# A change to a kernel

A Trainium2 kernel in raw Bass. Each change is traced through the code before it is run; then its result is given, and at the end why.

## The inputs

From the reference program:

~~~python
D_MODEL = 2048
BATCH = 1
SEQ = 256
DEPTH = 1
DEC_BATCH = 8
DEC_SEQ = 1
PAST_LEN = 2048
PAGE_SIZE = 128
D_MIX = D_MODEL
D_HGRN = D_MIX // 2
HGRN_DK = 128
HGRN_DV = 128
HGRN_HEADS = D_HGRN // HGRN_DV
D_FORGET = HGRN_HEADS * HGRN_DK
D_POOL = D_MIX - D_HGRN
POOL_WINDOWS = (2, 4, 8, 16)
N_POOL = len(POOL_WINDOWS)
D_PG = D_POOL // N_POOL
POOL_BUF = max(POOL_WINDOWS) - 1
D_IN = 2 * D_FORGET + 2 * D_HGRN + D_POOL
D_FF = -(-(8 * D_MODEL) // (3 * 256)) * 256
PLE_DIM = 256
CHUNK = 16
EPS = 1e-6
kernel_name = "hymba_hgrn2_multiscale_pool_decoder"
_drawn_inputs = setup_inputs
def setup_inputs(seed: int = 0) -> dict:
    key = jax.random.key(seed)
    ks = jax.random.split(key, 20)
    f32 = jnp.float32
    def nrm(k, shape, scale):
        return jax.random.normal(k, shape, f32) * scale
    def gain(k, shape):
        return 1.0 + 0.02 * jax.random.normal(k, shape, f32)
    return {
        'x_prompt': nrm(ks[0], (BATCH, SEQ, D_MODEL), 1.0),
        'x_sample': nrm(ks[1], (DEC_BATCH, DEC_SEQ, D_MODEL), 1.0),
        'state_hgrn': nrm(ks[2], (DEPTH, DEC_BATCH, HGRN_HEADS, HGRN_DK, HGRN_DV), 0.5),
        'state_pool': nrm(ks[3], (DEPTH, DEC_BATCH, POOL_BUF, D_POOL), 1.0),
        'p_prompt': nrm(ks[4], (DEPTH, BATCH, SEQ, PLE_DIM), 1.0),
        'p_sample': nrm(ks[5], (DEPTH, DEC_BATCH, DEC_SEQ, PLE_DIM), 1.0),
        'g_mix': gain(ks[6], (DEPTH, D_MODEL)),
        'w_in': nrm(ks[7], (DEPTH, D_MODEL, D_IN), D_MODEL ** -0.5),
        'lb_logits': nrm(ks[8], (DEPTH, D_FORGET), 0.5),
        'g_head': gain(ks[9], (DEPTH, HGRN_DV)),
        'w_pool': nrm(ks[10], (DEPTH, N_POOL, D_PG, D_PG), D_PG ** -0.5),
        'pool_scale': gain(ks[11], (DEPTH, D_POOL)),
        'w_out': nrm(ks[12], (DEPTH, D_MIX, D_MODEL), D_MIX ** -0.5),
        'g_ffn': gain(ks[13], (DEPTH, D_MODEL)),
        'w_gate_up': nrm(ks[14], (DEPTH, D_MODEL, 2 * D_FF), D_MODEL ** -0.5),
        'w_down': nrm(ks[15], (DEPTH, D_FF, D_MODEL), D_FF ** -0.5),
        'w_ple': nrm(ks[16], (DEPTH, PLE_DIM, D_MODEL), PLE_DIM ** -0.5),
        'g_ple': gain(ks[17], (DEPTH, D_MODEL)),
        'w_ple_gate': nrm(ks[18], (DEPTH, D_MODEL, D_MODEL), D_MODEL ** -0.5),
        'g_final': gain(ks[19], (D_MODEL,)),
    }
def setup_inputs(seed=0):
    import zlib
    import numpy as np
    out = dict(_drawn_inputs(seed))
    spreads = {}
    factors = {'g_head': 7.106, 'pool_scale': 5.444, 'g_ffn': 4.746, 'g_ple': 7.438, 'g_final': 2.91}
    for name, (base, spread) in spreads.items():
        noise = np.random.default_rng([zlib.crc32(name.encode()), seed]).standard_normal(out[name].shape)
        drawn = base * np.exp(spread * noise) if base else spread * noise
        out[name] = __import__('jax').numpy.asarray(drawn.astype(out[name].dtype))
    for name, factor in factors.items():
        out[name] = (out[name] * factor).astype(out[name].dtype)
    return out
~~~

## The kernel

This version passes the check below. Parts that the changes do not touch are left out, as marked.

~~~python
from contextlib import ExitStack
import numpy as np
import concourse.bass as bass
from concourse import mybir
ALU = mybir.AluOpType
ACT = mybir.ActivationFunctionType
F32 = mybir.dt.float32
F16 = mybir.dt.float16
U8 = mybir.dt.uint8
P = 128
D = 2048
KT = D // P
# ... lines 13 to 25 left out
LEVELS = 8
COLS = 512
BLOCK_KT = 2
TPG = COLS // P
# ... lines 30 to 43 left out
VEC_AT = {}
# ... lines 45 to 94 left out
for _ in range(OUT_GROUPS - 1):
    S_OUT_O.append(Stage(S_OUT_O[-1] if S_OUT_O else S_IN, 1, 4))
S_POOL = Stage(S_OUT_O[-1], 1, 2, closed=True)
S_OUT_O.append(Stage(S_POOL, 1, 4))
for _ in range(OUT_GROUPS):
    S_OUT_P.append(Stage(S_OUT_P[-1] if S_OUT_P else S_OUT_O[-1], 1, 4))
# ... lines 101 to 109 left out
IN_HALF = (0, 0, 0, 1, 1, 1, 0, 1, 0, 1)
IN_GATED = (0, 1, 3, 4, 6, 7)
# ... lines 112 to 180 left out
MASKS = P + 2 * (P - 2)
# ... lines 182 to 187 left out
def build(nc, io):
    with ExitStack() as ctx:
# ... lines 190 to 226 left out
        masks_f = big[:, 5 * D:5 * D + MASKS]
# ... lines 228 to 253 left out
        ident = sb("ident", [P, P])
        ones = sb("ones", [P, P])
        ident16 = sb("ident16", [P, P], F16)
        masks = sb("masks", [P, MASKS], U8)
# ... lines 258 to 295 left out
        id_in, c_in, v_in, p_in, buf_in = sem("id_in"), sem("c_in"), sem("v_in"), sem("p_in"), sem("buf_in")
# ... lines 297 to 301 left out
        x_blk_in, masks_ready, x_ready = sem("x_blk_in"), sem("masks_ready"), sem("x_ready")
# ... lines 303 to 329 left out
        w_in, w_out, w_ple, w_down, w_gate = (rows(io[n]) for n in ("w_in", "w_out", "w_ple", "w_down", "w_ple_gate"))
        w_gu = io["w_gate_up"].rearrange("o (k p) (s n) -> p (o k) s n", p=P, s=2)
        w_pool = io["w_pool"].rearrange("o g (k p) n -> p (o g) k n", p=P)
        block = ctx.enter_context(nc.Block())
        @block.sync
        def _(sp):
# ... lines 336 to 341 left out
                    dst = dst.rearrange("p (k s n) -> p k s n", k=BLOCK_KT, s=2)
                    for half in range(2):
                        sp.dma_start(dst[:, :, half, :], src[:, :, half, :]).then_inc(landed[s], 16)
                    return
                if len(src.shape) == 3:
                    dst = dst.rearrange("p (k n) -> p k n", k=src.shape[1])
                elif len(src.shape) == 4:
                    dst = dst.rearrange("p (g k n) -> p g k n", g=src.shape[1], k=src.shape[2])
                sp.dma_start(dst, src).then_inc(landed[s], 16)
            def std(w):
                return lambda i, j: w[:, 2 * j:2 * j + 2, bass.ds(i * COLS, COLS)]
            def one_tile(w):
                return lambda i, j: w[:, 8 * (j % 2):8 * (j % 2) + 8, (i * TPG + j // 2) * P:(i * TPG + j // 2 + 1) * P]
            def gate_up(i, j):
                return w_gu[:, 2 * j:2 * j + 2, :, bass.ds(i * 256, 256)]
            sp.dma_start(x_tok[:, 0, :], io["x_prompt"][0, 0:P, :]).then_inc(x_in[0], 16)
            sp.dma_start(x_tok[:, 1, :], io["x_prompt"][0, P:SEQ, :]).then_inc(x_in[1], 16)
            for i in range(S_IN.groups):
                for j in range(8):
                    load(S_IN, i, j, std(w_in)(IN_COLS[i], j), first=i == 0 and j < RAW_SLOTS)
            for i, st in enumerate(S_OUT_O):
                if i == OUT_GROUPS - 1:
                    for j in range(2):
                        load(S_POOL, 0, j, w_pool[:, 2 * j:2 * j + 2, :, :])
                for j in range(4):
                    load(st, 0, j, std(w_out)(i, j))
            for i, st in enumerate(S_OUT_P):
                for j in range(4):
                    load(st, 0, j, std(w_out)(i, 4 + j))
            for j in range(4):
                load(S_PLE, 0, j, w_ple[:, :, j * COLS:(j + 1) * COLS])
            with sp.Fori(0, S_FFN.groups) as i:
                for j in range(8):
                    load(S_FFN, i, j, gate_up(i, j))
            with sp.Fori(0, S_DOWN.groups) as i:
                for j in range(S_DOWN.bpg):
                    load(S_DOWN, i, j, std(w_down)(i, j))
            for j in range(8):
                load(S_GATE, 0, j, std(w_gate)(0, j))
            with sp.Fori(1, S_GATE.groups - 1) as i:
                for j in range(8):
                    load(S_GATE, i, j, std(w_gate)(i, j))
            for j in range(8):
                load(S_GATE, S_GATE.groups - 1, j, one_tile(w_gate)(S_GATE.groups - 1, j))
            for n, cols in enumerate((slice(0, Y_CUT), slice(Y_CUT, D))):
                sp.wait_ge(y_scaled_dve, n + 1)
                if n == 1:
                    sp.wait_ge(drained["dve"], drain_of("yp_3_0")[1])
                sp.dma_start(io["y_prompt"][0, 0:P, cols], y_tok[:, 0, cols]).then_inc(stored, 16)
            sp.wait_ge(y_scaled_dve, 3)
            sp.wait_ge(drained["act"], drain_of("yq_3")[1])
            sp.dma_start(io["y_sample"][:, 0, :].rearrange("b (c d) -> b c d", c=4), y_smp.rearrange("b (c d) -> b c d", c=4))\
                .then_inc(stored, 16)
            sp.wait_ge(stored, 16 * 5)
            sp.wait_ge(buf_stored, 16 * 3)
            sp.wait_ge(sf_out, 16 * QUADS)
            sp.wait_ge(state_out[0], 16 * PAIRS)
            sp.wait_ge(state_out[1], 16 * PAIRS)
        @block.gpsimd
        def _(pool):
            def load_state(h):
                pool.dma_start(state[:, h % 2, :, :], io["state_hgrn"][0, :, h, :, :].rearrange("b d v -> d b v"))\
                    .then_inc(state_in[h % 2], 16)
            for name, n in VEC_ROWS:
                at = VEC_AT[name][0]
                src = io[name].rearrange("a (k p) -> (a k) p", p=P) if name != "g_final" else \
# ... lines 408 to 414 stand in the diff
            pool.dma_start(ple_smp, io["p_sample"][0, :, 0, :]).then_inc(p_in, 16)
            pool.wait_ge(lo_done, 8)
            load_state(0)
            load_state(1)
            pool.wait_ge(drained["dve"], drain_of(f"n1_{KT - 1}")[1])
            pool.dma_start(buf_tok, io["state_pool"][0].rearrange("b j c -> (b j) c")).then_inc(buf_in, 16)
            pool.dma_start(io["new_pool_sample"][0, :, 0:POOL_BUF - 1, :], io["state_pool"][0, :, 1:POOL_BUF, :])\
                .then_inc(buf_stored, 16)
            nc.gpsimd.memset(scores[:, 0:2], 0.0)
            nc.gpsimd.memset(kv_wide[0], 0.0)
            for n in range(2):
                last = nc.gpsimd.memset(win[n][:, :, 0:WPAD], 0.0)
            last.then_inc(zero_ready, 1)
            pool.wait_ge(masks_ready, 1)
            def x_blocks(ns):
                for n in ns:
                    m, q = n // 4, n % 4
                    pool.wait_ge(lo_done, X_LOAD_AT + AHEAD + 2 * n // 3)
                    src = io["x_prompt"][0, 32 * m:32 * m + 32, :].rearrange("r (k q f) -> r k q f", q=4, f=32)
                    pool.dma_start(x_blk[32 * q:32 * q + 32, :, 32 * m:32 * m + 32], src[:, :, q, :]).then_inc(x_blk_in, 16)
            x_blocks(range(X_FIRST))
            for p in range(PAIRS):
                for h in (2 * p, 2 * p + 1):
                    pool.wait_ge(drained["dve"], drain_of(f"ou_{p}_3")[1])
                    pool.dma_start(io["new_hgrn_sample"][0, :, h, :, :].rearrange("b d v -> d b v"),
                                   state[:, h % 2, :, :]).then_inc(state_out[h % 2], 16)
                if p == 0:
                    x_blocks(range(X_FIRST, 4 * (SEQ // 32)))
                if p + 1 < PAIRS:
                    for h in (2 * p + 2, 2 * p + 3):
                        pool.wait_ge(s_lo_ready, h - 1)
                        pool.wait_ge(state_out[h % 2], 16 * (p + 1))
                        load_state(h)
                if p == 1:
                    pool.wait_ge(job_done, job_value("sb"))
                    nc.gpsimd.memset(kv_wide[1], 0.0).then_inc(zero_ready, 1)
            pool.wait_ge(drained["act"], drain_of("ut_1")[1])
            pool.dma_start(io["new_pool_prompt"][0, 0, :, :], u_last[0:POOL_BUF, :]).then_inc(buf_stored, 16)
            pool.dma_start(io["new_pool_sample"][0, :, POOL_BUF - 1, :], u_last[POOL_BUF:, :]).then_inc(buf_stored, 16)
            for k in range(1, KT, 2):
                pool.wait_ge(n_hi_ready, KT + k + 1)
                pool.wait_ge(xn_ready, X_SCALED + k + 1)
                nc.gpsimd.tensor_tensor(n_lo[:, k, :], ntmp(k), n_hi[:, k, :], ALU.subtract).then_inc(n_odd, 1)
        @block.scalar
        def _(act):
            def split(st, i, j):
                act.wait_ge(landed[st.raw_slot(j)], 16 * st.landed(i, j))
                b = st.block(i, j)
                if not (isinstance(b, int) and b < HL_SLOTS):
                    act.wait_ge(used, b - st.hl_before(i, j) + 1)
                nc.scalar.activation(hi[:, st.hl_slot(j), :], raw[:, st.raw_slot(j), :], ACT.Copy,
                                     scale=WSCALE).then_inc(hi_done, 1)
            def gates(st, i, ns, c, j=0, reuse=False):
                for n in ns:
                    if reuse:
                        act.wait_ge(acc_free, st.tile(i, n) - (TPG - 1))
                    wait_tile(act, st, i, n, j)
                    if st is S_IN and IN_KIND[i] == "f":
                        head, tail, smp = pieces(gate_t[:, n, :])
                        nc.scalar.activation(head, acc[:, n, 0:P], ACT.Sigmoid, scale=c)
                        nc.scalar.activation(backwards(tail), acc[:, n, P:SEQ], ACT.Sigmoid, scale=c)
                        nc.scalar.activation(smp, acc[:, n, SEQ:TOK], ACT.Sigmoid, scale=c).then_inc(gate_ready, 1)
                        continue
                    nc.scalar.activation(gate_t[:, n, :], acc[:, n, 0:TOK], ACT.Sigmoid, scale=c).then_inc(gate_ready, 1)
            def group(st, i, evac, nxt=None, between=None, done=AHEAD, late=0):
                for j in range(done, st.bpg):
# ... lines 481 to 494 left out
            act.dma_start(ident[:], io["c_ident"]).then_inc(id_in, 16)
            act.dma_start(x_smp, io["x_sample"][:, 0, :]).then_inc(x_in[2], 16)
# ... lines 497 to 543 left out
            def pack_keys(c, l):
                if l == 0:
                    act.wait_ge(acc_free, TPG * (3 * c + 2))
                    if c:
                        wait_job(f"lv_{c - 1}_{LEVELS - 2}")
# ... lines 549 to 557 left out
            def quad_part(c, r):
# ... lines 559 to 585 left out
                elif r == 22:
# ... lines 587 to 592 left out
                    act.dma_start(io["new_hgrn_prompt"][0, 0, 4 * c:4 * c + 4].rearrange("h d v -> d h v"), s_final[:])\
# ... lines 594 to 704 left out
            for n, cols in enumerate((slice(0, Y_CUT), slice(Y_CUT, Y_LATE))):
# ... lines 706 to 713 left out
                act.dma_start(io["y_prompt"][0, P:SEQ, cols], y_tok[:, 1, cols]).then_inc(stored, 16)
# ... lines 715 to 717 left out
        def _(dve):
            links = [0]
            stt, ts, tt = nc.vector.scalar_tensor_tensor, nc.vector.tensor_scalar, nc.vector.tensor_tensor
            def link(ins):
                if isinstance(ins, str):
                    dve.wait_ge(drained["dve"], drain_of(ins)[1])
                    return
                links[0] += 1
                ins.then_inc(chain, 1)
                dve.wait_ge(chain, links[0])
# ... lines 728 to 744 left out
            def newton(r, v, tmp):
                link(stt(tmp, r, -0.5, r, ALU.mult, ALU.mult))
                link(tt(tmp, tmp, v, ALU.mult))
                return stt(r, tmp, 1.5, r, ALU.add, ALU.mult)
            def token_rstd(name, n):
                ts(ss[:, 0:2], bank(name)[:, 0:2], 1.0 / D, EPS, ALU.mult, ALU.add)
                link(drain(ts(ss[0:NSAMP, 2:3], bank(name)[0:NSAMP, 2:3], 1.0 / D, EPS, ALU.mult, ALU.add), name))
# ... lines 752 to 754 left out
            def rstd_row(name, n):
                link(drain(ts(h_sq, bank(name)[:, 0:TOK], 1.0 / D, EPS, ALU.mult, ALU.add), name))
                nc.vector.reciprocal(rstd_bc, h_sq).then_inc(mean_ready, 1)
                dve.wait_ge(rstd_ready, n)
                return newton(rstd_bc, h_sq, tg32[:, 0, :])
            def drain(ins, name):
                ins.then_inc(drained["dve"], 1)
                return name
            def bank(name):
                return wrk[:, JOB[name] % JOB_BANKS, :]
            nc.vector.memset(idle16, 0.0).then_inc(idle_ready, 1)
            nc.vector.memset(ones[:], 1.0)
            nc.vector.memset(ss[:], 1.0)
            nc.vector.memset(ss10, 1.0).then_inc(const_ready, 1)
            dve.wait_ge(const_ready, 1)
            def half_squares(a):
                dve.wait_ge(x_in[a], 16)
                x = x_tok[:, a, HALF_D:]
                link(nc.vector.tensor_tensor_reduce(junk[:, HALF_D:], x, x, 1.0, 0.0, ALU.mult, ALU.add, sq_dve[:, a:a + 1]))
            half_squares(0)
            wait_job("xs")
            x_s = h_all[:, :, SEQ:TOK]
            link(drain(nc.vector.tensor_copy(x_s, bank("xs")[:, 0:KT * NSAMP].rearrange("p (k b) -> p k b", b=NSAMP)), "xs"))
            link(tt(xs_sq, x_s, x_s, ALU.mult))
            nc.vector.reduce_sum(xs_ssq, xs_sq.rearrange("p k b -> p b k"), axis=mybir.AxisListType.X).then_inc(xq_ready, 1)
            half_squares(1)
            wait_job("xq")
            drain(ts(ss10[:, 2:], bank("xq")[:, 0:NSAMP], 1.0 / D, EPS, ALU.mult, ALU.add), "xq")
            dve.wait_ge(sq_ready, 2)
            link(tt(ss10[:, 0:2], sq_act, sq_dve, ALU.add))
            link(ts(ss10[:, 0:2], ss10[:, 0:2], 1.0 / D, EPS, ALU.mult, ALU.add))
            dve.wait_ge(drained["dve"], drain_of("xq")[1])
            nc.vector.reciprocal(rs10, ss10).then_inc(mean_ready, 1)
            wait_job("vec")
            drain(nc.vector.tensor_copy(vec[:], bank("vec")[:, 0:NVEC]), "vec")
            dve.wait_ge(drained["dve"], drain_of("vec")[1])
            def v(name):
                at, n = VEC_AT[name]
                return vec[:, at:at + n]
            ts(gm8[:], v("g_mix"), NSCALE, None, ALU.mult).then_inc(const_ready, 1)
            dve.wait_ge(const_ready, 2)
            link(tt(xs_n, x_s, gm8[:].unsqueeze(2).to_broadcast([P, KT, NSAMP]), ALU.mult))
            dve.wait_ge(rstd_ready, 1)
            newton(rs10, ss10, nt10).then_inc(rs0_ready, 1)
            dve.wait_ge(rs0_ready, 1)
            def x_scaled(a, c):
                cols = slice(c * COLS, (c + 1) * COLS)
                ts(xn_tok[:, a, cols], x_tok[:, a, cols], rs10[:, a:a + 1], None, ALU.mult).then_inc(xn_ready, 1)
            def vectors():
                ts(gf8[:], v("g_ffn"), NSCALE, None, ALU.mult)
                ts(gh8[:], v("g_head"), NSCALE, None, ALU.mult)
                ts(ps8[:], v("pool_scale"), NSCALE * C_N, None, ALU.mult)
                tt(lbt[:, 0, :], v("lb_logits"), v("lb_logits"), ALU.subtract).then_inc(const_ready, 1)
            x_scaled(0, 0)
            tt(xs_n, xs_n, rs10[:, 2:].unsqueeze(1).to_broadcast([P, KT, NSAMP]), ALU.mult).then_inc(xs_ready, 1)
            split(S_IN, 0, 0)
            dve.wait_ge(ns_hi, 1)
            tt(n_lo[:, :, SEQ:TOK], xs_n, n_hi[:, :, SEQ:TOK], ALU.subtract).then_inc(ns_ready, 1)
            for k in range(KT):
                if k in EARLY_SPLITS:
                    split(S_IN, 0, EARLY_SPLITS.index(k) + 1)
                if k in (1, 3, 5):
                    x_scaled(0, k // 2 + 1)
                if k == VEC_K:
                    vectors()
                dve.wait_ge(n_hi_ready, k + 1)
                drain(stt(n_lo[:, k, 0:SEQ], bank(f"n1_{k}")[:, 0:SEQ], gm8[:, k:k + 1], n_hi[:, k, 0:SEQ],
# ... lines 822 to 830 stand in the diff
                link(ts(lbt[:, 3, :], lbt[:, 0, :], -1.0, 1.0, ALU.mult, ALU.add))
                link(ts(nomlb[:], lbt[:, 3, :], -1.0, None, ALU.mult))
            def ple_tokens():
                for k in range(2):
                    wait_job(f"pt_{k}")
                    link(ts(pt_hi[:, k, :], bank(f"pt_{k}")[:, 0:TOK], NSCALE, None, ALU.mult))
                    drain(stt(pt_lo[:, k, :], bank(f"pt_{k}")[:, 0:TOK], NSCALE, pt_hi[:, k, :],
                              ALU.mult, ALU.subtract), f"pt_{k}")
            def one(x, i, n=0):
                return x[:, bass.ds(i * TPG + n, 1)]
            def tile_of(x, i, n):
                return one(x, i, n).rearrange("p a t -> p (a t)")
            def evict_in(i):
                if i not in IN_GATED:
                    return
                gate0, at = IN_GATED.index(i) * TPG, TPG * IN_HALF[i]
                for n in range(TPG):
                    dve.wait_ge(gate_ready, gate0 + n + 1)
                    k = at + n
                    if IN_KIND[i] == "f":
                        ts(f_all[:, k, :], gate_t[:, n, :], lbt[:, 3, k:k + 1], lbt[:, 0, k:k + 1], ALU.mult, ALU.add)
                        ts(k_all[:, k, :], gate_t[:, n, :], nomlb[:, k:k + 1], lbt[:, 3, k:k + 1], ALU.mult, ALU.add)\
                            .then_inc(acc_free, 1)
                    elif IN_KIND[i] == "q":
                        head, tail, smp = pieces(q_all[:, k, :])
                        for dst, src, gate in zip((head, backwards(tail), smp), pieces(acc[:, n, :]), pieces(gate_t[:, n, :])):
                            last = stt(dst, src, C_N * QSCALE, gate, ALU.mult, ALU.mult)
                        last.then_inc(acc_free, 1)
                    else:
                        stt(sg_all[:, k, :], acc[:, n, 0:TOK], C_N, gate_t[:, n, :], ALU.mult, ALU.mult).then_inc(acc_free, 1)
            def halves(x, l):
                return x.rearrange("p h (n s k) -> p h n s k", s=2, k=1 << l)
            def level(c, l):
                hs, size = slice(4 * c, 4 * c + 4), 1 << l
                q, k, f = (halves(x[:, hs, 0:SEQ], l) for x in (q_all, k_all, f_all))
                wait_job(f"lv_{c}_{l}" if l < LEVELS - 1 else f"cr_{c}")
                dve.wait_ge(tot_ready, 7 * c + l)
                if l == LEVELS - 1:
                    shape = [P, 4, 1, size]
                    tt(k[:, :, :, 0], k[:, :, :, 0], f[:, :, :, 1, 0:1].to_broadcast(shape), ALU.mult).then_inc(lev_ready, 1)
                    return
                n = P // (2 * size)
                shape = [P, 4, n, size]
                for x, first in ((q, 1), (k, 0)):
                    for a in range(2):
                        at, own, other = slice(a * n, (a + 1) * n), first ^ a, 1 - (first ^ a)
                        last = tt(x[:, :, at, own], x[:, :, at, own], f[:, :, at, other, 0:1].to_broadcast(shape), ALU.mult)
                    last.then_inc(lev_ready, 1)
            def level_total(c, l):
                f = halves(f_all[:, 4 * c:4 * c + 4, 0:SEQ], l)
                dve.wait_ge(lev_ready, 16 * c + 2 * l + 3)
                tt(f[:, :, :, 0, 0], f[:, :, :, 0, 0], f[:, :, :, 1, 0], ALU.mult).then_inc(tot_ready, 1)
            def pair_states(p, bs):
                for h in range(2):
                    dve.wait_ge(state_in[h], 16 * (p + 1))
                for bb in bs:
                    name = f"ou_{p}_{bb}"
                    wait_job(name)
                    for n in range(4):
                        h, b = n // 2, 4 * (n % 2) + bb
                        s = state[:, h, b, :]
                        last = stt(s, s, f_all[:, 2 * p + h, SEQ + b:SEQ + b + 1], bank(name)[:, n * P:(n + 1) * P],
                                   ALU.mult, ALU.add)
                    drain(last, name)
            def sample_halves(c):
                hs, wide = slice(4 * c, 4 * c + 4), kv_wide[c]
# ... lines 897 to 899 left out
                link(ts(q16[:, hs, :, 0], q_s, Q_UP, None, ALU.mult))
# ... lines 901 to 904 left out
                link(nc.vector.tensor_copy(wide[1][:, :, :, 0:4:2], src[1]))
                tt(wide[0][:, :, :, 2:4], src[0], wide[0][:, :, :, 0:2], ALU.subtract)
                tt(wide[1][:, :, :, 1:4:2], src[1], wide[1][:, :, :, 0:4:2], ALU.subtract).then_inc(kv4_ready, 1)
            def take_diagonal(c):
# ... lines 909 to 912 left out
                for a in range(2):
                    wait_job(f"dg_{c}_{a}")
                    drain(nc.vector.copy_predicated(scores[:, a], masks[:, 0:P].unsqueeze(1).to_broadcast([P, 4, P]),
                                                    bank(f"dg_{c}_{a}").rearrange("p (h t) -> p h t", h=4)), f"dg_{c}_{a}")
            def take_scores(c, l):
# ... lines 918 to 920 left out
                if l == LEVELS - 2:
# ... lines 922 to 926 left out
                for a in range(2):
                    at = P + 2 * (P - (P >> l)) + a * n
                    mask = masks[:, at:at + n].unsqueeze(2)
# ... lines 930 to 948 left out
            def sample_rest(p, r):
# ... lines 950 to 955 left out
                elif r == 10:
# ... lines 957 to 959 left out
                    link(nc.vector.tensor_copy(o_smp[:, hs, :], parts[:, :, :, 1]))
                    drain(tt(o_smp[:, hs, :], o_smp[:, hs, :], parts[:, :, :, 0], ALU.add), f"os_{p}")
            def window(g):
# ... lines 963 to 968 left out
                link(tt(dst[:, :, WPAD + 1:], u[:, :, 1:SEQ], u[:, :, 0:SEQ - 1], ALU.add))
                m, n = 2, 1
                while m < w:
                    last, dst = dst, win[n % 2]
                    link(tt(dst[:, :, WPAD:], last[:, :, WPAD:], last[:, :, WPAD - m:WPAD - m + SEQ], ALU.add))
                    m, n = 2 * m, n + 1
                link(stt(dst[:, :, WPAD:WPAD + 16], dst[:, :, WPAD:WPAD + 16], float(w),
                         rcnt[:, g, :].unsqueeze(1).to_broadcast([P, 2, 16]), ALU.mult, ALU.mult))
                stt(u, dst[:, :, WPAD:], 1.0 / w, u, ALU.mult, ALU.subtract).then_inc(pool_ready, 1)
            def sample_windows():
                wait_job("ut_1")
                u_s = u_all[:, :, SEQ:TOK]
                link(tt(sb_sum[:], sb_sum[:], u_s, ALU.add))
# ... lines 982 to 1000 left out
            def sample_mix(c):
                hs = slice(4 * c, 4 * c + 4)
                link(stt(o_smp[:, hs], o_smp[:, hs], gh8[:, 0:1], sg_all[:, hs, SEQ:TOK], ALU.mult, ALU.mult))
                link(nc.vector.tensor_copy(m_hi[:, hs, SEQ:TOK], o_smp[:, hs]))
# ... lines 1005 to 1021 left out
            for b in range(MIX_END):
# ... lines 1023 to 1058 left out
                if b == RMS_AT:
                    dve.wait_ge(drained["act"], drain_of(f"o_{PAIRS - 1}")[1])
                    link(ts(ss_o[:], ss_o[:], 1.0 / P, EPS, ALU.mult, ALU.add))
                    nc.vector.reciprocal(rs_o[:], ss_o[:]).then_inc(mean_ready, 1)
                if b == ROOT_AT + 1:
                    dve.wait_ge(rstd_ready, 3)
                    link(newton(rs_o[:], ss_o[:], rt[:].rearrange("p (h a) -> p h a", a=2)))
# ... lines 1066 to 1068 left out
                if b == SAMPLE_ROOT_AT + 1:
                    dve.wait_ge(rstd_ready, 4)
                    link(newton(o_sq[:], o_ms[:], gate_t[:, 0, 0:HEADS * NSAMP].rearrange("p (h b) -> p h b", b=NSAMP)))
                    link(tt(o_smp[:], o_smp[:], o_sq[:], ALU.mult))
# ... lines 1073 to 1084 left out
                if b == OSS_AT:
                    wait_job("oss")
                    link(drain(ts(o_ms[:], bank("oss")[:, 0:64].rearrange("p (h b) -> p h b", b=NSAMP), 1.0 / P,
# ... lines 1088 to 1104 left out
            for a in range(2):
                ts(diag[:, a * P:(a + 1) * P], ident[:], rs[:, a:a + 1], None, ALU.mult)
            ts(diag_smp, ident[0:NSAMP, 0:NSAMP], rs[0:NSAMP, 2:3], None, ALU.mult).then_inc(diag_ready, 1)
# ... lines 1108 to 1191 left out
            at, n = VEC_AT["g_ple"]
            g_ple = vec[:, at:at + n]
# ... lines 1194 to 1226 left out
            link(drain(ts(ssp[0:NSAMP, 2:3], bank("ya")[0:NSAMP, 2:3], 1.0 / D, EPS, ALU.mult, ALU.add), "ya"))
# ... lines 1228 to 1230 left out
            link(drain(stt(ss[0:NSAMP, 2:3], bank("ys")[0:NSAMP, 2:3], 1.0 / D, ssp[0:NSAMP, 2:3], ALU.mult, ALU.add), "ys"))
# ... lines 1232 to 1241 left out
        def _(pe):
            mm = nc.tensor.matmul
            def stream(st, i, x_hi, x_lo, ready=None, layout=None, sigmoid_frees=False, woven=None):
                for j in range(st.bpg):
# ... lines 1246 to 1250 left out
                    for n in (j // 2,) if narrow else range(TPG):
# ... lines 1252 to 1258 left out
                        for kk in range(8 if narrow else BLOCK_KT):
                            at, kt = layout(j, n, kk) if layout else (kk * COLS + n * P, BLOCK_KT * j + kk)
                            if narrow:
                                at, kt = kk * P, 8 * (j % 2) + kk
                            wh = hi[:, st.hl_slot(j), at:at + P]
                            wl = lo[:, st.hl_slot(j), at:at + P]
# ... lines 1265 to 1297 left out
            for k in range(KT):
                last = nc.tensor.transpose(out[:, k * NSAMP:(k + 1) * NSAMP], x_smp[:, k * P:(k + 1) * P],
                                           ident[0:NSAMP, 0:NSAMP])
# ... lines 1301 to 1307 left out
            nc.tensor.transpose(job("vec")[:, 0:NVEC], vec_rows, ident[0:NVEC, 0:NVEC]).then_inc(job_done, 1)
# ... lines 1309 to 1313 left out
            def n_features(k):
# ... lines 1315 to 1318 left out
                nc.tensor.transpose(out[:, 0:P], xn_tok[:, 0, k * P:(k + 1) * P], ident[:])
                yield
                nc.tensor.transpose(out[:, P:SEQ], xn_tok[:, 1, k * P:(k + 1) * P], ident[:]).then_inc(job_done, 1)
# ... lines 1322 to 1334 left out
            def ple_features():
                pe.wait_ge(p_in, 32)
                outs = [job(f"pt_{k}") for k in range(2)]
                for k, out in enumerate(outs):
                    for a in range(2):
                        nc.tensor.transpose(out[:, a * P:(a + 1) * P], ple_tok[:, a, k * P:(k + 1) * P], ident[:])
                        yield
                for k, out in enumerate(outs):
                    nc.tensor.transpose(out[:, SEQ:TOK], ple_smp[:, k * P:(k + 1) * P], ident[0:NSAMP, 0:NSAMP])\
                        .then_inc(job_done, 1)
                yield
            def sample_kv(p):
                pe.wait_ge(kv4_ready, p // 2 + 1)
                out = job(f"kv_{p}").bitcast(F16)
                for n in range(8):
                    at = 16 * (p % 2) + 4 * (n % 4)
                    last = nc.tensor.transpose(out[:, n * P:(n + 1) * P],
                                               kv_wide[p // 2][:, n // 4, at:at + 4, :].rearrange("p c r -> p (c r)"),
# ... lines 1353 to 1356 left out
            def prompt_v(p):
                out = job(f"vt_{p}")
                for n in range(4):
                    last = nc.tensor.transpose(out[:, n * P:(n + 1) * P],
                                               v_all[:, 2 * p + n // 2, (n % 2) * P:(n % 2 + 1) * P], ident[:])
# ... lines 1362 to 1385 left out
            def level_scores(c, l):
# ... lines 1387 to 1390 left out
                for h in range(4):
                    q = q_all[:, 4 * c + h, 0:SEQ]
                    right = bass.AP(q.tensor, q.offset + size, [list(q.ap[0]), [P - size, 2], [2 * size, P >> (l + 1)], [1, size]])
                    last = mm(out[:, h * P:(h + 1) * P].rearrange("p (a n k) -> p a n k", a=2, k=size), k_pack[:, h, :], right,
# ... lines 1395 to 1407 left out
            def end_keys(p):
                out = job(f"ks_{p}")
                pe.wait_ge(lev_ready, 16 * (p // 2) + 16)
                for n in range(4):
                    last = nc.tensor.transpose(out[:, n * P:(n + 1) * P],
                                               k_all[:, 2 * p + n // 2, (n % 2) * P:(n % 2 + 1) * P], ident[:])
                    if n == 3:
                        last.then_inc(job_done, 1)
                    yield
            def pair_out(p):
                c = p // 2
                out = job(f"o_{p}")
                pe.wait_ge(drained["dve"], drain_of(f"lv_{c}_{LEVELS - 2}")[1])
                pe.wait_ge(drained["act"], drain_of(f"cr_{c}")[1])
                for h in range(2):
                    hq = 2 * (p % 2) + h
                    mm(out[:, 2 * h * P:(2 * h + 1) * P], scores[:, 0, hq, :], v_tok[:, hq, 0, :], start=True, stop=True)
                    yield
                    o1 = out[:, (2 * h + 1) * P:(2 * h + 2) * P]
                    mm(o1, scores[:, 2, hq, :], v_tok[:, hq, 0, :], start=True, stop=False)
                    yield
                    last = mm(o1, scores[:, 1, hq, :], v_tok[:, hq, 1, :], start=False, stop=True)
                    if h == 1:
                        last.then_inc(job_done, 1)
                    yield
            def end_states(c):
                out = job(f"sf_{c}")
                pe.wait_ge(drained["act"], drain_of(f"ks_{2 * c + 1}")[1])
                for h in range(4):
                    mm(out[:, h * P:(h + 1) * P], k_end_tok[:, h, 0, :], v_tok[:, h, 0, :], start=True, stop=False)
                    yield
                    last = mm(out[:, h * P:(h + 1) * P], k_end_tok[:, h, 1, :], v_tok[:, h, 1, :], start=False, stop=True)
                    if h == 3:
                        last.then_inc(job_done, 1)
                    yield
            def quad_jobs(c, r):
                if r == 0:
                    yield from diagonal(c)
                elif r in range(2, 16, 2):
                    yield from level_scores(c, r // 2 - 1)
                elif r in (9, 11):
                    yield from prompt_v(2 * c + (r - 9) // 2)
                elif r == 16:
                    yield from cross_scores(c)
                elif r in (18, 19):
                    yield from end_keys(2 * c + r - 18)
                elif r in (20, 21):
                    yield from pair_out(2 * c + r - 20)
                elif r == 22:
                    yield from end_states(c)
            def sample_jobs(p, r):
                if r == 0:
                    yield from sample_kv(p)
                elif r in (2, 4):
                    outer(p, (r - 2, r - 1))
                    yield
                elif r == 10:
                    out = job(f"os_{p}")
                    pe.wait_ge(q16_ready, p // 2 + 1)
                    pe.wait_ge(s_lo_ready, 2 * p + 2)
                    for n in range(2 * NSAMP):
                        h, b = n // NSAMP, n % NSAMP
                        mm(out[:, 2 * n:2 * n + 2], s_hi[h][:, b, :], q16[:, 2 * p + h, b, 0:2], start=True, stop=False)
                        last = mm(out[:, 2 * n:2 * n + 1], s_lo[h][:, b, :], q16[:, 2 * p + h, b, 0:1],
                                  start=False, stop=True)
                    last.then_inc(job_done, 1)
# ... lines 1474 to 1480 stand in the diff
                              start=True, stop=True)
                    if k == 7:
                        last.then_inc(job_done, 1)
                    yield
            def last_u(n):
                pe.wait_ge(acc_free, (9 + n) * TPG)
                out = job(f"ut_{n}")
                for k in range(4):
                    last = nc.tensor.transpose(out[0:POOL_BUF + NSAMP, k * P:(k + 1) * P],
                                               u_all[:, 4 * n + k, SEQ - POOL_BUF:TOK], ident[:])
                    if k == 3:
                        last.then_inc(job_done, 1)
                    yield
            def sample_sums():
                out = job("oss")
                pe.wait_ge(osq_ready, 1)
                mm(out[:, 0:64], ones[:], o_sq[:].rearrange("p h b -> p (h b)"), start=True, stop=True).then_inc(job_done, 1)
                yield
            def o_features(j):
                out = job(f"ot_{j}")
                pe.wait_ge(xn_o, 4 * (j + 1))
                for n in range(4):
                    last = nc.tensor.transpose(out[:, n * P:(n + 1) * P], o_tok[:, 2 * j + n // 2, n % 2, :],
                                               backwards(ident[:]) if n % 2 else ident[:])
                    if n == 3:
                        last.then_inc(job_done, 1)
                    yield
            def in_jobs(b):
                if b == PT_AT:
                    yield from ple_features()
                for c in range(QUADS):
                    yield from quad_jobs(c, b - QUAD_AT[c])
                for p in range(PAIRS):
                    yield from sample_jobs(p, b - SAMPLE_AT[p])
                if b == BUF_AT:
                    yield from buffer_sums()
                if b in U_LAST_AT:
                    yield from last_u(U_LAST_AT.index(b))
                if b == OSS_AT:
                    yield from sample_sums()
                if b in O_MIX_AT:
                    yield from o_features(O_MIX_AT.index(b))
            for i in range(1, S_IN.groups):
                stream(S_IN, i, n_hi, n_lo, woven=lambda j: in_jobs(8 * i + j))
            def out_ready(j):
                if j == 0:
                    pe.wait_ge(drained["dve"], drain_of("ot_1")[1])
                    pe.wait_ge(mix_ready, 2)
                if j == 2:
                    pe.wait_ge(drained["dve"], drain_of(f"ot_{PAIRS - 1}")[1])
            for i, st in enumerate(S_OUT_O):
                if i == OUT_GROUPS - 1:
                    pe.wait_ge(pd_ready, 2)
                    stream(S_POOL, 0, pd_hi, pd_lo,
                           layout=lambda j, n, kk: ((n // 2 * 2 + kk) * 256 + n % 2 * P, 2 * (2 * j + n // 2) + kk))
                stream(st, 0, m_hi, m_lo, ready=out_ready if i == 0 else None,
                       woven=lambda j: in_jobs(IN_BLOCKS + 4 * i + j))
            pe.wait_ge(acc_free, S_POOL.t_end)
            for st in S_OUT_P:
                stream(st, 0, m_hi, m_lo, layout=lambda j, n, kk: (kk * COLS + n * P, 8 + BLOCK_KT * j + kk))
            def token_sums(name, summed, value):
                out = job(name)
                pe.wait_ge(summed, value)
                for n in range(3):
                    m = P if n < 2 else NSAMP
                    last = mm(out[0:m, n:n + 1], h_ssq[:, n * P:n * P + m], ones[:, 0:1], start=True, stop=True)
# ... lines 1547 to 1549 left out
                    token_sums("hs", out_chain, TPG + KT)
                if j == 2:
                    out = job("hb")
                    pe.wait_ge(diag_ready, 1)
                    mm(out[:, 0:SEQ], ones[:], diag, start=True, stop=True)
                    mm(out[:, SEQ:TOK], ones[0:NSAMP, :], diag_smp, start=True, stop=True).then_inc(job_done, 1)
            stream(S_PLE, 0, pt_hi, pt_lo, ready=sum_h, layout=lambda j, n, kk: (kk * COLS + n * P, kk))
            def ffn_ready(j):
                pe.wait_ge(n_ready, j + 1)
                pe.wait_ge(n_odd, j + 1)
            with pe.Fori(0, S_FFN.groups) as i:
                stream(S_FFN, i, n_hi, n_lo, ready=ffn_ready)
            out = job("es")
            pe.wait_ge(esum_ready, 2 * KT)
            mm(out[:, 0:TOK], ones[:], e_ssq, start=True, stop=True).then_inc(job_done, 1)
            with pe.Fori(0, S_DOWN.groups) as i:
                stream(S_DOWN, i, ff_hi, ff_lo, ready=lambda j: pe.wait_ge(ff_ready, j + 1))
            def y_transposes(c):
                ks = Y_GROUPS[c]
                pe.wait_ge(hg_ready, ks[-1] + 1)
                for a in range(2):
                    out = job(f"yp_{c}_{a}")
                    for n, k in enumerate(ks):
                        last = nc.tensor.transpose(out[:, n * P:(n + 1) * P], h_all[:, k, a * P:(a + 1) * P], ident[:])
                        if k == ks[-1]:
                            last.then_inc(job_done, 1)
                        yield
                out = job(f"yq_{c}")
                for n, k in enumerate(ks):
                    last = nc.tensor.transpose(out[0:NSAMP, n * P:(n + 1) * P], h_all[:, k, SEQ:TOK], ident[:])
                last.then_inc(job_done, 1)
                yield
            stream(S_GATE, 0, n_hi, n_lo, ready=lambda j: pe.wait_ge(n_ready, KT // 2 + 2 * j + 2))
            with pe.Fori(1, S_GATE.groups - 1) as i:
                stream(S_GATE, i, n_hi, n_lo, sigmoid_frees=True)
            stream(S_GATE, S_GATE.groups - 1, n_hi, n_lo, sigmoid_frees=True,
                   woven=lambda j: y_transposes(Y_AT.index(j)) if j in Y_AT else iter(()))
            def square_sums(name, src, done):
                out = job(name)
                pe.wait_ge(gate_chain, done)
                for n in range(3):
                    m = P if n < 2 else NSAMP
                    last = mm(out[0:m, n:n + 1], src[:, n * P:n * P + m], ones[:, 0:1], start=True, stop=True)
                last.then_inc(job_done, 1)
            def late_y(out, a, ks):
                rows, toks = (P, slice(a * P, (a + 1) * P)) if a < 2 else (NSAMP, slice(SEQ, TOK))
                for k in ks:
                    last = nc.tensor.transpose(out[0:rows, (k - 12) * P:(k - 11) * P], h_all[:, k, toks], ident[:])
                return last
            square_sums("ya", h_ssq, (KT - 1) * 3)
            pe.wait_ge(hg_ready, KT - 1)
            late = [job(f"yp_3_{a}") for a in range(2)]
            for a in range(2):
                late_y(late[a], a, range(12, 15))
            square_sums("ys", h_sq, (KT - 1) * 3 + 2)
            pe.wait_ge(hg_ready, KT)
            for a in range(2):
                late_y(late[a], a, (15,)).then_inc(job_done, 1)
            late_y(job("yq_3"), 2, range(12, 16)).then_inc(job_done, 1)
_INS = ["x_prompt", "x_sample", "state_hgrn", "state_pool", "p_prompt", "p_sample", "g_mix", "w_in", "lb_logits",
        "g_head", "w_pool", "pool_scale", "w_out", "g_ffn", "w_gate_up", "w_down", "w_ple", "g_ple", "w_ple_gate",
        "g_final"]
_OUTS = [("y_prompt", (1, SEQ, D)), ("y_sample", (NSAMP, 1, D)), ("new_hgrn_prompt", (1, 1, HEADS, DK, P)),
         ("new_pool_prompt", (1, 1, POOL_BUF, 1024)), ("new_hgrn_sample", (1, NSAMP, HEADS, DK, P)),
         ("new_pool_sample", (1, NSAMP, POOL_BUF, 1024))]
# ... lines 1615 to 1623 stand in the diff
    win = np.zeros((NSAMP, POOL_BUF, 4, NSAMP), np.float32)
    for g, w in enumerate(WINDOWS):
        rcnt[:, g] = 1.0 / np.minimum(np.arange(16) + 1, w)
        for b in range(NSAMP):
            win[b, POOL_BUF - (w - 1):, g, b] = 1.0
    return {"c_ident": np.eye(P, dtype=np.float32), "c_masks": masks, "c_rcnt": rcnt, "c_delta": delta,
            "c_win": win.reshape(NSAMP * POOL_BUF, 4, NSAMP)}
def kernel(**inputs):
    import concourse.bacc as _bacc
    from concourse.bass_utils import run_bass_kernel_spmd as _run
    nc = _bacc.Bacc("TRN2", target_bir_lowering=False, num_devices=1)
    arrays, io = {}, {}
    given = {n: np.ascontiguousarray(inputs[n]) for n in _INS} | _constants()
    for name, a in given.items():
        arrays[f"in_{name}_dram"] = a
        io[name] = nc.dram_tensor(f"in_{name}_dram", a.shape, mybir.dt.from_np(a.dtype), kind="ExternalInput").ap()
    for name, shape in _OUTS:
        io[name] = nc.dram_tensor(f"out_{name}_dram", shape, F32, kind="ExternalOutput").ap()
    build(nc, io)
    r = _run(nc, [arrays], core_ids=[0])
    return tuple(r.results[0][f"out_{name}_dram"] for name, _ in _OUTS)
~~~

## The check

Each version is built for the chip and then run in the instruction-level simulator with its race detector on. The run must end, and the outputs must be finite and agree with the reference within bounds. A version can fail by a data race, a semaphore race, a deadlock, NaN or inf, wrong values, a read of memory that it has not written, or a refusal by the build. The simulator fills memory that was never written with NaN and refuses most reads of bytes that still belong to an earlier tile.

## Change 1, to the kernel above

~~~diff
--- before.py
+++ after.py
@@ -408,7 +408,6 @@
                     io[name].rearrange("(k p) -> k p", p=P)
                 pool.dma_start(vec_rows[at:at + n, :], src).then_inc(v_in, 16)
             pool.wait_ge(x_in[1], 16)
-            pool.dma_start(masks_f, io["c_masks"]).then_inc(c_in, 16)
             pool.dma_start(rcnt[:], io["c_rcnt"]).then_inc(c_in, 16)
             pool.dma_start(win_sel[:], io["c_win"]).then_inc(c_in, 16)
             pool.dma_start(ple_tok, io["p_prompt"][0, 0].rearrange("(a p) d -> p a d", p=P)).then_inc(p_in, 16)
@@ -822,9 +821,17 @@
                           ALU.mult, ALU.subtract), f"n1_{k}")
             def constants():
                 dve.wait_ge(rstd_ready, 2)
-                dve.wait_ge(c_in, 48)
+                dve.wait_ge(c_in, 32)
                 nc.vector.tensor_copy(ident16[:], ident[:])
-                nc.vector.tensor_copy(masks[:], masks_f).then_inc(masks_ready, 1)
+                nc.vector.tensor_copy(masks[:, 0:P], ident[:])
+                for l in range(LEVELS - 2):
+                    for a in range(2):
+                        at, n = P + 2 * (P - (P >> l)) + a * (64 >> l), 64 >> l
+                        last = nc.vector.reduce_sum(masks_f[:, at:at + n],
+                                                    ident[:].rearrange("p (n s k) -> p n s k", s=2, k=1 << l)[:, :, a],
+                                                    axis=mybir.AxisListType.X)
+                link(last)
+                nc.vector.tensor_copy(masks[:, P:], masks_f[:, P:]).then_inc(masks_ready, 1)
                 link(nc.vector.reciprocal(lbt[:, 2, :], lbt[:, 1, :]))
                 link(tt(lbt[:, 2, :], lbt[:, 1, :], lbt[:, 2, :], ALU.mult))
                 link(tt(lbt[:, 0, :], lbt[:, 2, :], lbt[:, 2, :], ALU.subtract))
@@ -1474,7 +1481,7 @@
                     yield
             def buffer_sums():
                 pe.wait_ge(buf_in, 16)
-                pe.wait_ge(c_in, 16 * 3)
+                pe.wait_ge(c_in, 16 * 2)
                 out = job("sb")
                 for k in range(8):
                     last = mm(out[:, k * NSAMP:(k + 1) * NSAMP], buf_tok[:, k * P:(k + 1) * P], win_sel[:, k // 2, :],
@@ -1615,9 +1622,9 @@
 def _constants():
     s, t = np.arange(P)[:, None], np.arange(P)[None, :]
     masks = [s == t]
-    for l in range(LEVELS - 2):
-        for a in range(2):
-            masks.append((s >> (l + 1) == t[:, 0:64 >> l]) & ((s >> l) % 2 == a))
+    for l in range(LEVELS - 1):
+        right = t[:, (t[0] >> l) % 2 == 1]
+        masks.append((s >> (l + 1) == right >> (l + 1)) & ((s >> l) % 2 == 0))
     masks = np.concatenate(masks, 1).astype(np.float32)
     delta = np.tile(np.eye(NSAMP, dtype=np.float32), (4, 1))
     rcnt = np.zeros((P, 4, 16), np.float32)
~~~

### Trace

1. Hunks in order.
 - Pool: the DMA `masks_f <- c_masks` with its `c_in` increment goes. The DMAs of `rcnt` and `win_sel` on `c_in` stay.
 - DVE `constants()`: the wait falls from 48 to 32. `masks[:, 0:P]` is copied from `ident`. Twelve `reduce_sum` write `masks_f`, a `link` follows, then `masks[:, P:]` is copied from `masks_f` with `masks_ready`.
 - PE `buffer_sums`: `c_in` 48 becomes 32.
 - `_constants`: `c_masks` is built by another formula with `LEVELS - 1` levels.

2. `c_in` count. The printed increments left are `rcnt` (+16) and `win_sel` (+16), so the final value is 32. Both printed waits ask for 32, the complete total, so no partial mix of the two DMAs can satisfy them. The Trainium skill (DMA: Bandwidth & Descriptors) says only the full increment shows that data landed, and 32 is the full sum of both. `win_sel` read in `buffer_sums` and `rcnt` read in `window` are therefore landed after their waits. A third increment or another wait of 48 in a left-out line is not visible. `buffer_sums` was retargeted together with `constants`, and the old total of 48 equals exactly the three printed DMAs, so no hidden increment existed.

3. Does the mask loop cover `masks_f[:, P:]` exactly? `MASKS = 128 + 2*126 = 380`.
 - l=0: `at = 128 + 0 + a*64`, n=64, covering 128..191 and 192..255.
 - l=1: `at = 128 + 2*64 = 256`, n=32, covering 256..287 and 288..319.
 - l=3: `at = 128 + 2*(128-16) = 352`, n=8, covering 352..367.
 - l=5: `at = 128 + 2*(128-4) = 376`, n=2, covering 376..377 and 378..379.
 
 l=2 covers 320..351 and l=4 covers 368..375. The union is 128..379 with no gap and no overlap. The copy reads `masks_f[:, P:]`, columns 128..379, so the unwritten columns 0..127 of `masks_f` are not read. `masks[:, 0:P]` comes directly from `ident`. No unwritten byte is read.

4. Are the values the same? Old: entry (s, t) is `(s >> (l+1) == t) & ((s >> l) % 2 == a)`. New: `ident` viewed as `p (n s k)` with s=2, k=2^l, so column index = n*2^(l+1) + s*2^l + k. Taking s=a and summing k gives 1 when p lies in block n and half a, that is p>>(l+1)==n and (p>>l)%2==a.
 - l=0, a=1: entry (3,1) sums `ident[3,3]` = 1; old: 3>>1=1 and 3%2=1, true.
 - l=5, a=0: n=1, columns 64..95; row 70 gives 1; old: 70>>6=1 and (70>>5)%2=0, true.
 
 Every sum has at most one nonzero term, so the results are exactly 0.0 or 1.0 and convert to U8 exactly. The layout also matches the reader in `take_scores`: `at = P + 2 * (P - (P >> l)) + a * n`. The value of n there is in a left-out line, and the change does not touch that reader.

5. Are the shapes and operands legal? `[:, :, a]` on the four-dimensional view leaves [P, n, k]; at l=0 it is [128, 64, 1], a reduction over one element, element step 2 in n. At l=5 it is [128, 2, 32]. Output is [128, n]. The earlier `reduce_sum(xs_ssq, xs_sq.rearrange("p k b -> p b k"), axis=...X)` has the same rank pattern. The input is fp32 `ident` in SBUF, and `masks_f` took an fp32 DMA from `c_masks`, so no low-precision sum is involved. VectorE may reduce along the free axis; the partition axis is not touched. A size-one innermost axis remains an explicit dimension in the view, as in `halves` at l=0; its handling by the builder gives only a small residual doubt.

6. Ordering on DVE. Only the last `reduce_sum` carries the `link`. Does that cover the other eleven? The Trainium skill (PSUM page) calls the VectorE queue strict FIFO, and the VectorE page describes the pipe being emptied before the next op. The writes are disjoint, so they need no order among themselves. The reader `tensor_copy(masks[:, P:], masks_f[:, P:])` comes after `dve.wait_ge(chain, links[0])`, which the last reduction meets on completion. This supplies the semaphore that the VectorE page demands for a same-engine read after write. It closes at `link(last)`.

7. `ident` reads. `ident` is filled by the ACT DMA with `id_in`. Does DVE reach it safely? The transposes for job `xs` use `ident[0:NSAMP, 0:NSAMP]` on PE, and DVE waits `wait_job("xs")` and `wait_job("vec")` before `constants()`. The PE wait on `id_in` is in left-out lines. The retained `tensor_copy(ident16[:], ident[:])` stands immediately before the new reads, under the same waits; PE consumed `ident` before signalling those jobs. No printed line writes `ident` again, and end-of-kernel transposes still use it, so there is no write hazard for the new reads.

8. Memory reuse of `masks_f = big[:, 5 * D:5 * D + MASKS]`. Can the new DVE writes hit another tenant? Formerly the DMA filled the region after `x_in[1]`, and the contents had to survive until the copy in `constants()`. Hence no other writer could use it in that interval, and an earlier reader had to be finished before the DMA. The new writes fall inside that interval, immediately before the same copy. A later tenant must be ordered after the final copy, for which a wait for `masks_ready` serves; Pool does so by `pool.wait_ge(masks_ready, 1)` before `x_blocks`. That increment is on the final copy, which follows the reductions through the link. Reuse is ordered.

9. Readers of `masks`. `take_diagonal` reads `masks[:, 0:P]` on DVE. Its new copy precedes `link(last)`, and further links such as `link(nc.vector.reciprocal(lbt[:, 2, :], ...))` follow the second copy. Completion of those later instructions covers both mask copies before the first predicate read. U8 output is written to SBUF, where a 1-byte element is legal.

10. Deadlock check. The extra `link` raises `links[0]` and `chain` by one together; later values follow the Python counter. `masks_ready` is still incremented once. DVE's new work waits on nothing beyond `chain`, `rstd_ready` and `c_in`. Pool issues the two `c_in` DMAs after only `x_in[1]`, before any wait for `masks_ready`, so no cycle forms.

11. `_constants`. `t[0]` has 128 entries; each boolean selection gives 64 columns for l=0..6. The concatenation is 128 + 7*64 = 576 columns of shape [128, 576], valid numpy. `kernel` declares the DRAM tensor from `a.shape`, so the size agrees. The sole printed reader of `io["c_masks"]` was the removed DMA. The new content is therefore unused: could its different layout reach the scores? No, since `masks` derives from `ident` only. An unused input tensor is harmless as far as the printed lines show.

12. Weighing. No fault was found. The riskiest new access is the read of `masks_f[:, P:]` after twelve partial writes; it is closed by the exact coverage of 128..379 and by `link(last)`. Residual risk lies in unseen `c_in` waits and in the size-one reduction at l=0. The forecast is that the version passes.

Verdict before the run: it passes the check (chance of passing: 91 in 100).

### Result

The version passed the check. It also gave the right result on a Trainium2 chip.

## Why change 1 passed

A near version deadlocked:

~~~text
DeadlockException: Deadlock detected!
simulate(): machine quiescent with 6 timeline(s) still parked — deadlock:
  The program has branches, so an instruction said to be still to come may never run.
  Core 0: PE is stuck at I-5820 (EventSemaphore, just before kernel.py:1487): c_in (Sem117) is 32 and must be >= 48. Everything found on this core that adds to it has run; PL I-709 (DMACopy, kernel.py:412) is the last in program order.
[cut]
~~~

From that version to this one:

~~~diff
--- before.py
+++ after.py
@@ -1482,5 +1482,5 @@
             def buffer_sums():
                 pe.wait_ge(buf_in, 16)
-                pe.wait_ge(c_in, 16 * 3)
+                pe.wait_ge(c_in, 16 * 2)
                 out = job("sb")
                 for k in range(8):
~~~

Change 1 removes one of three DMAs that add 16 to `c_in`, leaving `rcnt` and `win_sel`, so the total is 32. The easiest break was a wait left at the old total. Both printed waits were lowered: `dve.wait_ge(c_in, 32)` and `pe.wait_ge(c_in, 16 * 2)`. The near version differs only in keeping `pe.wait_ge(c_in, 16 * 3)` in `buffer_sums`. Its message names PE stuck with `c_in` at 32 and needing 48, with every increment found already run. The rule, from the code and the message, is that a wait may not exceed the sum of its increments. The DMA page adds that only the full sum shows both loads landed, and 32 is that sum.

The data also holds. The twelve sums write columns 128 to 379 of `masks_f`, exactly what `masks_f[:, P:]` reads. Each sum meets at most one 1 of `ident`, giving the old mask values. `link(last)` waits for the last sum before the copy. The VectorE page requires such protection for a same-engine read after write. The eleven earlier sums precede it in the strict FIFO that the PSUM page states. The changed `c_masks` array has no printed reader left. The simulator pass and the separate correct chip run agree with this.

The trace in hindsight. Step 2 decided it: two increments of 16 against two waits for 32. Steps 3, 4 and 6 closed the mask data. Step 2's inference that no hidden `c_in` increment existed is confirmed by the near version's message. The result settles the doubt in step 5 about the size-one reduction at l=0. Step 7 rested on a left-out PE wait for `id_in`. Step 8 took Pool's wait on `masks_ready` as guarding the reused bytes, though the placement of `x_blk` is left out; the pass shows no race there in the simulator.

To carry over. When a change removes a DMA that increments a shared semaphore, re-add the remaining increments and compare every wait on that semaphore, on every engine, with the new total. When computed values replace the loaded ones, also check that their writes cover all that is read.
